# A change to a kernel

A Trainium2 kernel in Tile. Each change is traced through the code before it is run; then its result is given, and at the end why.

## The inputs

From the reference program:

~~~python
D_MODEL = 1024
BATCH = 1
SEQ = 256
DEPTH = 1
HEAD_DIM = 64
ATT_WIDTH = D_MODEL // 2
RWKV_WIDTH = D_MODEL - ATT_WIDTH
ATT_HEADS = ATT_WIDTH // HEAD_DIM
RWKV_HEADS = RWKV_WIDTH // HEAD_DIM
MIX_WIDTH = ATT_WIDTH + RWKV_WIDTH
DILATED_PATTERNS = ((128, 1), (512, 4), (2048, 16))
DECAY_LORA = 64
AAA_LORA = 64
GATE_LORA = 128
SHIFT_WIDTH = 3 * RWKV_WIDTH + DECAY_LORA + AAA_LORA + GATE_LORA
IN_WIDTH = 3 * ATT_WIDTH + SHIFT_WIDTH
PEER_N_KEYS = 128
PEER_N_EXPERTS = PEER_N_KEYS * PEER_N_KEYS
PEER_HEADS = 8
PEER_KEY_DIM = 256
PEER_TOPK = 16
PEER_TOKEN_BLOCK = 128
NORM_EPS = 1e-6
LNX_EPS = 64e-5
MASK_VALUE = -1e30
DEPTH_2 = 2
ROPE_THETA = 10000.0
GM_HEADS = D_MODEL // 2 // HEAD_DIM
GM_CHUNK = 128
NSA_HEADS = D_MODEL // 2 // HEAD_DIM
NSA_KV = NSA_HEADS // 4
NSA_HPG = NSA_HEADS // NSA_KV
CMP_LEN = 32
CMP_STRIDE = 16
SEL_BLOCK = 64
SEL_TOPN = 8
WINDOW = 512
Q_BLOCK = 128
POOL_WIDTH = D_MODEL // 2
POOL_WINDOWS = (2, 4, 8, 16)
S5_GROUP_CH = 16
def setup_inputs(seed=0):
    out = dict(first_inputs(seed))
    for name, value in second_inputs(seed + 1).items():
        if name != "x":
            out[name + "_2"] = value
    return out
def setup_inputs(seed=0):
    import zlib
    import numpy as np
    out = dict(_drawn_inputs(seed))
    spreads = {}
    factors = {'norm1_g': 2.911,
     'q_norm_g': 8.0,
     'k_norm_g': 8.0,
     'w_decay_up': 5.082,
     'k_k': 3.239,
     'lnx_g': 5.521,
     'lnx_b': 31.437,
     'norm2_g': 7.29}
    for name, (base, spread) in spreads.items():
        noise = np.random.default_rng([zlib.crc32(name.encode()), seed]).standard_normal(out[name].shape)
        drawn = base * np.exp(spread * noise) if base else spread * noise
        out[name] = __import__('jax').numpy.asarray(drawn.astype(out[name].dtype))
    for name, factor in factors.items():
        out[name] = (out[name] * factor).astype(out[name].dtype)
    return out
~~~

## The kernel

This version passes the check below. Parts that the changes do not touch are left out, as marked.

~~~python
import math
from contextlib import ExitStack
import numpy as np
import concourse.bass as bass
import concourse.tile as tile
from concourse import mybir
from concourse._compat import with_exitstack
from concourse.masks import make_identity
F = mybir.dt.float32
FR = mybir.dt.float32r
BF = mybir.dt.bfloat16
I32 = mybir.dt.int32
U32 = mybir.dt.uint32
AF = mybir.ActivationFunctionType
OP = mybir.AluOpType
# ... lines 16 to 24 left out
HALVES = slice(0, 64), slice(64, 128)
class K:
    def __init__(self, ctx, tc, a, out, dbg):
# ... lines 28 to 30 left out
        self.ps = ctx.enter_context(tc.tile_pool(reuse_waits="tile", name="ps", bufs=4, space=bass.MemoryType.PSUM))
# ... lines 32 to 34 left out
        self.zeroed = {}
# ... lines 36 to 38 left out
        self.ident = c.tile([128, 128], F, name="ident")
        make_identity(nc, self.ident)
        self.ones = c.tile([128, 128], FR, name="ones_r")
        nc.vector.tensor_scalar(self.ones, self.ident, 0.0, 1.0, op0=OP.mult, op1=OP.add)
        self.xT = c.tile([128, 8, T], F, name="xT")
        self.one = c.tile([128, 1], F, name="one")
# ... lines 45 to 49 left out
    def psum(self, shape, dt=F, tag="g", bufs=None):
        self.n += 1
        return self.ps.tile(shape, dt, name=f"{tag}{self.n}", tag=tag, bufs=bufs)
    def pw(self, shape):
        self.turn = (self.turn + 1) % 3
        return self.psum(shape, tag="o", bufs=2) if self.turn == 2 else self.psum(shape)
# ... lines 56 to 71 left out
    def split(self, v):
        nc = self.nc
        _, nk, n = v.shape
# ... lines 75 to 77 left out
        self.sub.tensor_tensor(l, v, h.bitcast(F), op=OP.subtract)
        return h, l
    def mm3(self, out, sh, sl, mh, ml, first, last):
# ... lines 81 to 83 left out
        nc.tensor.matmul(out, sl, mh, start=False, stop=last)
# ... lines 85 to 118 left out
        self.sub.tensor_tensor(l, sq, h.bitcast(F), op=OP.subtract)
# ... lines 120 to 152 left out
class Last:
# ... lines 154 to 159 left out
        self.sums = pool.tile([128, 2, 8], F, name="sums")
    def chunk(self, c):
        k, nc = self.k, self.k.nc
        n = slice(c * 128, (c + 1) * 128)
        p = k.psum([128, 2, 128])
        for t in range(2):
            nc.tensor.transpose(p[:, t], k.xT[:, c, t * 128:(t + 1) * 128], k.ident)
# ... lines 167 to 171 left out
        nc.vector.tensor_tensor(self.o[:, :, n], p, self.g[:, None, n].to_broadcast([128, 2, 128]), op=OP.mult)
    def done(self):
        k, nc, o = self.k, self.k.nc, self.o
        r = k.xs.tile([128, 2], F, name="r")
        nc.vector.tensor_reduce(r, self.sums, axis=AX.X, op=OP.add)
# ... lines 177 to 205 left out
        at = end = now
# ... lines 207 to 218 left out
def columns(k, pool, rows, name, eng):
    nc = k.nc
    n = sum(r for _, r in rows)
    v = pool.tile([128, 128], F, name=name + "r")
    nc.vector.memset(v, 0.0)
    at, where = 0, {}
# ... lines 225 to 229 left out
    k.tc.keep_in_program_order(nc.tensor.transpose(p, v, k.ident))
# ... lines 231 to 235 left out
def modulation(k, pool, px):
# ... lines 237 to 243 left out
    def on_pe(pe, meanwhile):
        p = k.psum([128, 512], tag="o", bufs=2)
        for c in range(8):
            r, v = k.load(a["ada_w"][0], c, 1, 0, 2048)
            for j in range(4):
                pe.matmul(p[32 * j:32 * j + 32, :], ct[:, c:c + 1].to_broadcast([128, 32]), v[:, 0, 512 * j:512 * j + 512],
# ... lines 250 to 252 left out
        with k.tc.high_priority(SOON):
# ... lines 254 to 256 left out
            for i in range(4):
                pe.transpose(q[:, i, :], s[:, i * 128:(i + 1) * 128], k.ident)
# ... lines 259 to 279 left out
def load_x(k, pool):
# ... lines 281 to 284 left out
    for c in range(8):
        p = k.psum([128, T])
        for t in range(2):
            nc.tensor.transpose(p[:, t * 128:(t + 1) * 128], xn[:, t, c * 128:(c + 1) * 128], k.ident)
        nc.any.tensor_copy(k.xT[:, c], p)
def modulated(k, pool, tmp, g, shift, scale, R):
    nc = k.nc
    with k.tc.high_priority(SOON):
        ac = tmp.tile([128, 8], F, name="ac")
        nc.vector.scalar_tensor_tensor(ac, scale, 1.0, g, op0=OP.add, op1=OP.mult)
        xh = pool.tile([128, 8, T], FR, name="xh")
        xl = pool.tile([128, 8, T], FR, name="xl")
        for c in range(8):
            m = tmp.tile([128, T], F, name="mh", bufs=2)
            nc.vector.scalar_tensor_tensor(m, k.xT[:, c], ac[:, c:c + 1], R, op0=OP.mult, op1=OP.mult)
            nc.scalar.activation(xh[:, c], m, AF.Identity, bias=shift[:, c:c + 1])
            nc.vector.scalar_tensor_tensor(xl[:, c], m, shift[:, c:c + 1], xh[:, c].bitcast(F),
                                           op0=OP.add, op1=OP.subtract)
    return xh, xl
def proj_t(k, w, xh, xl, n0, n, use, nk=8, k0=0):
    for _ in proj_t_steps(k, w, xh, xl, n0, n, use, nk, k0):
        pass
def proj_t_steps(k, w, xh, xl, n0, n, use, nk=8, k0=0):
    xh, xl = (x if callable(x) else (lambda c, x=x: x[:, c]) for x in (xh, xl))
    for b0 in range(0, n, 256):
        nb = min(256, n - b0)
        r, v = k.load(w, k0, nk, n0 + b0, nb)
        next(k.beside, None)
        for j in range(nb // 128):
            h, l = k.split(v[:, :, j * 128:(j + 1) * 128])
            p = k.psum([128, T])
            for c in range(nk):
                k.mm3(p, h[:, c], l[:, c], xh(k0 + c), xl(k0 + c), c == 0, c == nk - 1)
                if c % 4 == 3 or c == nk - 1:
                    yield
            use(b0 // 128 + j, p)
def proj_n(k, w, xh, xl, n0, n, use, nk=8):
    for _ in proj_n_steps(k, w, xh, xl, n0, n, use, nk):
        pass
def proj_n_steps(k, w, xh, xl, n0, n, use, nk=8):
    for b0 in range(0, n, 256):
        r, v = k.load(w, 0, nk, n0 + b0, 256)
        next(k.beside, None)
        ps = [k.psum([128, 256]) for t in range(2)]
        for k0 in range(0, nk, 4):
            h, l = k.split(v[:, k0:k0 + 4])
            for t in range(2):
                s = slice(t * 128, (t + 1) * 128)
                for c in range(k0, k0 + 4):
                    k.mm3(ps[t], xh[:, c, s], xl[:, c, s], h[:, c - k0], l[:, c - k0], c == 0, c == nk - 1)
                yield
        for t in range(2):
            use(t, b0, ps[t])
def rsqrt(k, new, p, scale, eps):
    nc = k.nc
    v, y, t = (new(x) for x in ("rsv", "rsy", "rst"))
    if scale is None:
        nc.vector.tensor_scalar(v, p, eps, None, op0=OP.max)
    else:
        nc.vector.tensor_scalar(v, p, scale, eps, op0=OP.mult, op1=OP.add)
    nc.scalar.activation(y, v, AF.Abs_reciprocal_sqrt)
    nc.vector.tensor_mul(t, y, y)
    nc.vector.scalar_tensor_tensor(t, t, -0.5, v, op0=OP.mult, op1=OP.mult)
    nc.vector.scalar_tensor_tensor(y, t, 1.5, y, op0=OP.add, op1=OP.mult)
    return y
def masks(k, keep, pool):
    nc = k.nc
    pi = pool.tile([128, 128], I32, name="pi")
    fi = pool.tile([128, 128], I32, name="fi")
    nc.gpsimd.iota(pi, pattern=[[0, 128]], base=0, channel_multiplier=1)
    nc.gpsimd.iota(fi, pattern=[[1, 128]], base=0, channel_multiplier=0)
    xi = pool.tile([128, 128], I32, name="xi")
# ... lines 357 to 379 stand in the diff
    nc.gpsimd.memset(k.selc, 0.0)
    for c in range(4):
        nc.gpsimd.memset(k.selc[0:64, c, 2 * c:2 * c + 1], 1.0)
        nc.gpsimd.memset(k.selc[64:128, c, 2 * c + 1:2 * c + 2], 1.0)
    k.selb = pool.tile([8, 4, 2, 64], F, name="selb")
    nc.gpsimd.memset(k.selb, 1.0)
    nc.gpsimd.affine_select(k.selb, k.selb, pattern=[[-2, 4], [-1, 2], [0, 64]], base=0, channel_multiplier=1,
                            compare_op=OP.is_equal, fill=0.0)
def head_sums(k, xs, out):
    for c in range(4):
        k.nc.tensor.matmul(out, k.selc[:, c], xs[:, c], start=c == 0, stop=c == 3)
def head_bcast(k, y, c, out, start=True, stop=True, **kw):
    k.nc.tensor.matmul(out, k.selb[:, c].rearrange("p a b -> p (a b)"), y, start=start, stop=stop, **kw)
def dilated_bias(k, keep, pool):
    nc = k.nc
    dl = pool.tile([128, 2, T], I32, name="dl")
    nc.gpsimd.iota(dl, pattern=[[128, 2], [-1, T]], base=0, channel_multiplier=1)
    df = keep.tile([128, 2, T], F, name="df")
    nc.vector.tensor_copy(df, dl)
    nc.scalar.activation(df, df, AF.Abs)
    cnt = pool.tile([128, 2, T], F, name="cnt")
    nc.vector.tensor_scalar(cnt, df, 64.0, None, op0=OP.is_le)
    mi = pool.tile([128, 2, T], I32, name="mi")
    for d in (4, 16):
        nc.vector.tensor_scalar(mi, dl, d - 1, None, op0=OP.bitwise_and)
        nc.vector.scalar_tensor_tensor(cnt, mi, 0.0, cnt, op0=OP.is_equal, op1=OP.add)
    lc = keep.tile([128, 2, T], F, name="lc")
    t = pool.tile([128, 2, T], F, name="lt")
    nc.vector.tensor_scalar(lc, cnt, 0.0, NEG, op0=OP.is_equal, op1=OP.mult)
    for c in (2, 3):
        nc.vector.tensor_scalar(t, cnt, float(c), math.log(c), op0=OP.is_equal, op1=OP.mult)
        nc.vector.tensor_tensor(lc, lc, t, op=OP.add)
    k.bias = df, lc
def dilated_attention(k, pool, qn, kn, vn, att, h):
    nc = k.nc
    df, lc = k.bias
    rows = slice(64 * (h % 2), 64 * (h % 2) + 64)
    slope = 2.0 ** (-(h + 1))
    b = pool.tile([128, 2, T], F, name="bias", bufs=1)
    nc.gpsimd.tensor_scalar(b, df, -slope, None, op0=OP.mult)
    nc.gpsimd.tensor_tensor(b, b, lc, op=OP.add)
    yield HOLD
    ps = k.pw([128, 2, T])
    for t in range(2):
        nc.tensor.matmul(ps[:, t], qn[h // 2][rows, t * 128:(t + 1) * 128], kn[h // 2][rows], start=True, stop=True)
    s = pool.tile([128, 2, T], F, name="sc")
    nc.vector.scalar_tensor_tensor(s, ps, 0.125, b, op0=OP.mult, op1=OP.add)
    yield HOLD
    m = pool.tile([128, 2], F, name="smx", bufs=4)
    nc.vector.tensor_reduce(m, s, axis=AX.X, op=OP.max)
    nc.vector.tensor_scalar(m, m, -1.0, None, op0=OP.mult)
    den = pool.tile([128, 2], F, name="sden", bufs=4)
    yield HOLD
    for t in range(2):
        nc.scalar.activation(s[:, t], s[:, t], AF.Exp, bias=m[:, t:t + 1], accum_out=den[:, t:t + 1])
    yield HOLD
    nc.vector.reciprocal(den, den)
    for t in range(2):
        nc.vector.tensor_scalar(s[:, t], s[:, t], den[:, t:t + 1], None, op0=OP.mult)
    yield HOLD
    p = k.pw([128, 2, T])
    for kt in range(2):
        for t in range(2):
            nc.tensor.transpose(p[:, kt, t * 128:(t + 1) * 128], s[:, t, kt * 128:(kt + 1) * 128], k.ident)
    pT = b
    nc.any.tensor_copy(pT, p)
    yield HOLD
    po = k.pw([128, T])
    for kt in range(2):
        nc.tensor.matmul(po[rows], vn[:, kt, h * 64:(h + 1) * 64], pT[:, kt], start=kt == 0, stop=kt == 1)
    nc.any.tensor_copy(att[rows, h // 2], po[rows])
# ... lines 451 to 461 left out
class Pair:
# ... lines 463 to 467 left out
    def t1(self, name):
        keep = name[:2] in ("vn", "na", "kd", "bo")
        return self.pool.tile([128, T], F, name=name + (str(self.q % 2) if keep else ""))
    def t2(self, name, shape):
        return self.pool.tile(shape, F, name=name + (str(self.q % 2) if name[:3] != "btk" else ""))
    def blocks(self, pool, name, shape):
        k = self.k
        if name not in k.zeroed:
            k.zeroed[name] = pool.tile(shape, F, name=name)
            k.nc.gpsimd.memset(k.zeroed[name], 0.0)
        return k.zeroed[name]
    def ymm(self, half, o, l, r, last=False):
        self.k.nc.tensor.matmul(o, l, r, start=half not in self.begun, stop=last, skip_group_check=True)
        self.begun.add(half)
    def prepare(self):
# ... lines 483 to 485 left out
        self.vn = self.t1("vn").rearrange("p (t x) -> p t x", t=2)
        p = k.pw([128, 2, 128])
        for t in range(2):
            nc.tensor.transpose(p[:, t], self.vT[:, t * 128:(t + 1) * 128], k.ident)
        nc.any.tensor_copy(self.vn, p)
        self.kd, self.ar, self.az, self.btk, self.nbk, self.na, self.cd = ([] for _ in range(7))
        for d in range(2):
            ag, ld = self.t1(f"ag{d}"), self.t1(f"ld{d}")
            ps = []
            for row in (64, 0):
                p = k.pw([128, T])
                nc.tensor.matmul(p, k.wda[row:row + 64, d, q * 128:(q + 1) * 128], th[row:row + 64], start=True, stop=True)
                ps.append(p)
            for o, p, w0 in ((ag, ps[0], k.ha0), (ld, ps[1], k.hw0)):
                nc.scalar.activation(o, p, AF.Tanh, bias=col(w0[:, 4 * d:]), scale=0.5)
            yield
            nc.vector.tensor_scalar(ag, ag, 0.5, 0.5, op0=OP.mult, op1=OP.add)
            e = -0.5 * math.exp(-0.5)
            nc.vector.tensor_scalar(ld, ld, e, e, op0=OP.mult, op1=OP.add)
            L = self.t1(f"L{d}")
            way = slice(None) if d == 0 else slice(None, None, -1)
            nc.vector.tensor_tensor_scan(L[:, way], k.reset, ld[:, way], 0.0, op0=OP.mult, op1=OP.add)
            kd = self.t1(f"kd{d}")
            nc.vector.tensor_scalar(kd, ag, col(V["k_a"]), col(k.ka1), op0=OP.mult, op1=OP.add)
            nc.vector.tensor_mul(kd, kd, self.kT)
            self.kd.append(kd)
            nc.vector.tensor_sub(ld, L, ld)
            nc.scalar.activation(ld, ld, AF.Exp)
            ep = self.t1(f"ep{d}")
            nc.scalar.activation(ep, L, AF.Exp)
            nc.scalar.activation(L, L, AF.Exp, scale=-1.0)
            ar = self.t2(f"ar{d}", [128, 2, 2, 128])
            v3 = lambda x: x.rearrange("p (a b) -> p a b", a=2)
            nc.vector.scalar_tensor_tensor(ar[:, :, 0], v3(self.kk), -1.0, v3(ld), op0=OP.mult, op1=OP.mult)
            nc.gpsimd.tensor_tensor(ar[:, :, 1], v3(self.rT), v3(ep), op=OP.mult)
            az = self.blocks(self.pool, f"az{d}", [128, 2, 2, 2, 128])
            for i, h in enumerate(HALVES):
                nc.scalar.activation(az[h, :, i], ar[h], AF.Copy)
            cd = self.pool.tile([128, 4], F, name="cd", bufs=6)
            nc.vector.tensor_copy(cd, ep.rearrange("p (n t) -> p n t", t=64)[:, :, 63 if d == 0 else 0])
            btk = self.t2(f"btk{d}", [128, 2, T])
            nc.vector.tensor_mul(ag, ag, self.kk)
            nc.vector.tensor_mul(btk[:, 0], ag, L)
            nc.vector.tensor_mul(btk[:, 1], kd, L)
            yield
            nbk = self.t2(f"nbk{d}", [128, 2, 2, 128])
            p = k.pw([128, 2, 2, 128])
            for x in range(2):
                for t in range(2):
                    nc.tensor.transpose(p[:, x, t], btk[:, x, t * 128:(t + 1) * 128], k.ident)
            nc.any.tensor_copy(nbk, p)
            na = self.t1(f"na{d}").rearrange("p (t x) -> p t x", t=2)
            p = k.pw([128, 2, 128])
            for t in range(2):
                nc.tensor.transpose(p[:, t], ar[:, t, 0], k.ident)
            nc.any.tensor_copy(na, p)
            yield
            for l, x in ((self.ar, ar), (self.az, az), (self.btk, btk), (self.nbk, nbk), (self.na, na), (self.cd, cd)):
                l.append(x)
        kb = self.kd[0]
        nc.gpsimd.tensor_tensor(kb, kb, self.kd[1], op=OP.add)
        nc.vector.scalar_tensor_tensor(kb, kb, col(k.rk2), self.rT, op0=OP.mult, op1=OP.mult)
        yield
        p = k.pw([128, T])
        nc.tensor.matmul(p, k.bm, kb, start=True, stop=True)
# ... lines 551 to 562 stand in the diff
            for c, r in enumerate(HALVES):
                n = slice(t * 128 + 64 * c, t * 128 + 64 * c + 64)
# ... lines 565 to 612 stand in the diff
            self.W[d] = pool.tile([128, 2, 2, 128], F, name=f"W{d}{self.q % 2}")
        p = k.pw([128, 2, 128])
        for i in range(2):
            s = slice(64 * i, 64 * i + 64)
            nc.tensor.matmul(p[:, 0, s], tt[:, i], z0[:, s], start=True, stop=True)
        for i in range(2):
            s = slice(64 * i, 64 * i + 64)
            nc.tensor.matmul(p[s, 1], self.na[d][:, t, s], tt[:, i], start=True, stop=True)
        nc.any.tensor_copy(self.W[d][:, t], p)
    def states(self):
        k, nc, pool, yp = self.k, self.k.nc, self.late, self.yp
        cur = [None, None]
        for step in range(4):
            for d in range(2):
                c = step if d == 0 else 3 - step
                t, r = c // 2, slice(64 * (c % 2), 64 * (c % 2) + 64)
                W, nbk, cd = self.W[d], self.nbk[d], self.cd[d]
                u = W[:, t, 0]
                if step:
                    p = k.pw([128, 128])
                    nc.tensor.matmul(p[r], W[:, t, 1, r], cur[d], start=True, stop=True)
                    self.ymm(0, yp[:, c * 64:(c + 1) * 64], cur[d], self.ar[d][:, t, 1, r])
                    nc.vector.tensor_add(u[r], u[r], p[r])
                    yield
                if step < 3:
                    p = k.pw([128, 128])
                    nc.tensor.matmul(p, nbk[r, 1, t], self.vn[r, t], start=True, stop=False)
                    nc.tensor.matmul(p, nbk[r, 0, t], u[r], start=False, stop=True)
                    sn = pool.tile([128, 128], F, name="sn", bufs=6)
                    if step:
                        st = pool.tile([128, 128], F, name="st", bufs=2)
                        nc.vector.tensor_add(st, cur[d], p)
                        p = st
                    nc.vector.scalar_tensor_tensor(sn, p, cd[:, c:c + 1], k.bm, op0=OP.mult, op1=OP.mult)
                    cur[d] = sn
                    yield
        for d in range(2):
            for t in range(2):
                for i in range(2):
                    r = slice(64 * i, 64 * i + 64)
                    self.ymm(i, yp[r, t * 128:(t + 1) * 128], self.W[d][:, t, 0, r], self.PB[d][t][:, i],
                             last=d == 1 and t == 1)
    def finish(self, out):
        k, nc, V, q = self.k, self.k.nc, self.k.V1, self.q
        col = lambda v: v[:, q:q + 1]
        y, sq = (self.late.tile([128, T], F, name=x) for x in ("y", "sq"))
        nc.any.tensor_copy(y, self.yp)
        yield
        p = k.pw([128, T])
        nc.tensor.matmul(p, k.bm, y, start=True, stop=True)
        nc.vector.scalar_tensor_tensor(y, p, -1.0 / 64, y, op0=OP.mult, op1=OP.add)
        nc.scalar.activation(sq, y, AF.Square)
        yield
        p = k.pw([128, T])
        nc.tensor.matmul(p, k.bm, sq, start=True, stop=True)
        rs = rsqrt(k, lambda x: sq if x == "rst" else self.late.tile([128, T], F, name=x), p, 1.0 / 64, 64e-5)
        nc.vector.scalar_tensor_tensor(y, y, col(V["lnx_g"]), rs, op0=OP.mult, op1=OP.mult)
        nc.vector.scalar_tensor_tensor(y, y, col(V["lnx_b"]), self.bon, op0=OP.add, op1=OP.add)
        yield
        p = k.pw([128, T])
        nc.tensor.matmul(p, k.gup[:, q * 128:(q + 1) * 128], self.lora[1], start=True, stop=True)
        nc.vector.tensor_mul(out, y, p)
        k.debug("rw", out, lambda o: o.rearrange("(c p) t -> p c t", p=128)[:, q])
def first_half(k):
    nc, a, tc = k.nc, k.a, k.tc
    with ExitStack() as es:
        k.raws(es)
        pool = es.enter_context(tc.tile_pool(reuse_waits="tile", name="pa", bufs=1))
        mix = [pool.tile([128, 4, T], F, name=x) for x in ("att", "rw")]
        early = ExitStack()
        px = early.enter_context(tc.tile_pool(reuse_waits="tile", name="px", bufs=1))
        k.mod, on_pe, on_dve = modulation(k, pool, px)
        mod = k.mod
        load_x(k, px)
        pe = Ordered(tc, nc.tensor)
        rms = Rms(k, px, pe, nc.vector)
        R = mix[0][:, 0]
        V1 = [(("n2", vec(a["norm2_g"][0])), 8),
              (("mp", vec(a["mu_prev"][0])), 14), (("mn", vec(a["mu_next"][0])), 14),
              (("w0", a["w_decay0"][0].rearrange("d (n p) -> (d n) p", p=128)), 8),
              (("a0", a["a_gate0"][0].rearrange("d (n p) -> (d n) p", p=128)), 8),
              (("k_k", vec(a["k_k"][0])), 4), (("k_a", vec(a["k_a"][0])), 4),
              (("r_k", a["r_k"][0].rearrange("(n h) e -> n (h e)", h=2)), 4),
              (("lnx_g", vec(a["lnx_g"][0])), 4), (("lnx_b", vec(a["lnx_b"][0])), 4)]
        for nm, key in (("qg", "q_norm_g"), ("kg", "k_norm_g")):
            V1.append(((nm, bass.AP(tensor=a[key].tensor, offset=a[key].offset, ap=[[0, 1], [0, 2], [1, 64]])), 1))
        def meanwhile():
            for c in range(8):
                rms.chunk(c)
            rms.done(R)
            masks(k, pool, px)
            dilated_bias(k, pool, px)
        on_pe(pe, meanwhile)
        k.V1 = columns(k, px, V1, "V1", nc.scalar)
        k.V2 = columns(k, px, [(("nw", a["norm_w_2"].rearrange("l j (n p) -> (l j n) p", p=128)), 48),
                               (("psc", vec(a["pool_scale_2"][0])), 4)], "V2", nc.scalar)
        V = k.V1
        early.close()
        by4 = lambda name: [pool.tile([128, T], F, name=f"{name}{c}", tag=f"{name}{c}") for c in range(4)]
        zr = [by4(f"zr{i}") for i in range(3)]
        lo = [pool.tile([128, T], F, name=f"lora{i}") for i in range(2)]
        w = a["w_in"][0]
        qk = [by4(f"qk{i}") for i in range(2)]
        vn = pool.tile([128, 2, 512], F, name="vna")
        kk = pool.tile([128, 4, T], F, name="kk")
        pr = es.enter_context(tc.tile_pool(reuse_waits="tile", name="pr", bufs=1))
        k.wda = pr.tile([128, 2, 512], F, name="wda")
        nc.scalar.dma_start(k.wda[0:64], a["w_decay_up"][0].rearrange("d r n -> r d n"))
        nc.scalar.dma_start(k.wda[64:128], a["a_gate_up"][0].rearrange("d r n -> r d n"))
        k.gup = pr.tile([128, 512], F, name="gup")
        nc.scalar.dma_start(k.gup, a["g_up"][0])
        pairs = [Pair(k, pr, q, zr, kk, lo) for q in range(4)]
        with ExitStack() as e2:
# ... lines 726 to 756 left out
            def between(steps):
                for n, _ in enumerate(steps):
# ... lines 759 to 763 left out
            between(proj_t_steps(k, w, hh, hl, 3072, 256, lambda c, p: token_shift(k, pz, p, 12 + c, mu, lo[c])))
            nc.scalar.activation(lo[0][0:64], lo[0][0:64], AF.Tanh)
            nc.scalar.activation(lo[1], lo[1], AF.Tanh, scale=0.5)
            nc.vector.tensor_scalar(lo[1], lo[1], 0.5, 0.5, op0=OP.mult, op1=OP.add)
# ... lines 768 to 784 left out
            between(proj_n_steps(k, w, hh, hl, 1024, 512, lambda t, b0, p: nc.any.tensor_copy(vn[:, t, b0:b0 + 256], p)))
            for x in beside:
                for _ in x:
                    pass
        with ExitStack() as e2:
# ... lines 790 to 792 left out
            first, last = [], []
            for q in range(4):
# ... lines 795 to 800 left out
                for d, t in ((0, 0), (1, 1), (0, 1), (1, 0)):
                    first.append((("s", q, d, t), pairs[q].start(d, t), ((("pre", q),) if q else ())
                                  + (((q - 1, d, t),) if q else ())))
                    last.append(((q, d, t), pairs[q].tile(d, t), (("s", q, d, t),)))
            heads = [(("att", h), dilated_attention(k, pt, qk[0], qk[1], vn, mix[0], h), (("att", h - 1),) if h else ())
# ... lines 806 to 826 left out
            weave(nc, ada + heads + first + last + outs + [("ow", last_weights(), ("oa", ("pre", 3)))])
# ... lines 828 to 832 left out
        for c in range(8):
            p = k.psum([128, T])
            n = slice(c * 128, (c + 1) * 128)
# ... lines 836 to 843 left out
        self.tc, self.engine = tc, engine
# ... lines 845 to 849 left out
        self.ap, self.at, self.names = ap, 0, {}
    def tile(self, shape, dt, name, bufs=1):
        n = math.prod(shape[1:])
        if name not in self.names:
            assert dt in (F, FR) and self.at + n * bufs <= self.ap.shape[1], (name, self.at)
            self.names[name] = [[self.ap[:, self.at + i * n:self.at + i * n + n] for i in range(bufs)], 0]
            self.at += n * bufs
        turns = self.names[name]
        v = turns[0][turns[1] % bufs][:shape[0]]
        turns[1] += 1
        v = v if dt == F else v.bitcast(dt)
        if len(shape) > 2:
            names = "abcd"[:len(shape) - 1]
            v = v.rearrange(f"p ({' '.join(names)}) -> p {' '.join(names)}", **dict(zip(names, shape[1:])))
        return v
def peer(k, then):
# ... lines 866 to 870 left out
    with ExitStack() as es:
# ... lines 872 to 891 left out
        for i, nm in enumerate(("peer_sub_keys1", "peer_sub_keys2")):
# ... lines 893 to 895 left out
            nc.tensor.transpose(p, skn, k.ident)
            nc.any.tensor_copy(sk[:, i], p)
# ... lines 898 to 913 left out
        def looked_up():
            if late:
                o, x = late.pop()
                V.tensor_reduce(o, x, axis=AX.X, op=OP.add)
        def topk(h, t, s):
# ... lines 919 to 926 left out
            V.tensor_tensor(cand, v[:, 0, :, None].to_broadcast([128, 16, 16]),
                                    v[:, 1, None, :].to_broadcast([128, 16, 16]), op=OP.add)
# ... lines 929 to 933 left out
            V.tensor_scalar(ij[:, 1], tp, 15, None, op0=OP.bitwise_and)
# ... lines 935 to 939 left out
            V.tensor_tensor(oh.rearrange("p i e n -> p (i e) n"),
                                    ijf.rearrange("p i e -> p (i e)")[:, :, None].to_broadcast([128, 32, 16]),
                                    i16[:, None, :].to_broadcast([128, 32, 16]), op=OP.is_equal)
            P.tensor_tensor(oh, oh, ixf[:, :, None, :].to_broadcast([128, 2, 16, 16]), op=OP.mult)
            late.append((nat[t][:, 0:2, h], oh))
            yield 1
        def gates(t):
# ... lines 947 to 950 left out
            V.tensor_tensor(g, g, m[:, :, None].to_broadcast([128, 8, 16]), op=OP.subtract)
            A.activation(g, g, AF.Exp)
            yield 2 * pace
            V.tensor_reduce(m, g, axis=AX.X, op=OP.add)
            V.reciprocal(m, m)
            V.tensor_tensor(g, g, m[:, :, None].to_broadcast([128, 8, 16]), op=OP.mult)
            yield 2 * pace
            p = k.psum([128, 3, 128])
            for i in range(3):
                nc.tensor.transpose(p[:, i], nat[t][:, i].rearrange("p h e -> p (h e)"), k.ident)
# ... lines 961 to 964 left out
        def spread(pool, first):
            i128 = k.psum([128, 128], tag="o", bufs=2)
            V.tensor_copy(i128, i128s)
            def ones(t0):
                b, g = (pool.tile([128, N, 128], F, name=f"one{i}", bufs=2) for i in range(2))
                for o, i in ((b, 0), (g, 1)):
                    V.tensor_tensor(o, i128[:, None, :].to_broadcast([128, N, 128]),
                                    pick[:, i, t0:t0 + N, None].to_broadcast([128, N, 128]), op=OP.is_equal)
# ... lines 973 to 1003 left out
        def prepare(j):
# ... lines 1005 to 1008 left out
            for b in (0, 512):
                s = slice(b, b + 512)
# ... lines 1011 to 1047 left out
        def use(c, p):
            q = arena.tile([128, T], F, name="qT", bufs=4)
            nc.any.tensor_copy(q, p)
# ... lines 1051 to 1054 left out
        for _ in proj_t_steps(k, a["peer_w_query"][0], hh, hl, 0, 2048, use):
# ... lines 1056 to 1071 left out
        G.append(es.enter_context(tc.tile_pool(reuse_waits="tile", name="ph", bufs=1)).tile([128, NB - NA, T], F, name="G1"))
# ... lines 1073 to 1087 left out
        yp = [k.psum([128, 2, T], tag=("o", "y")[i // 2], bufs=2) for i in range(4)]
# ... lines 1089 to 1092 left out
        def second(i):
# ... lines 1094 to 1100 left out
            for b, eng in ((0, nc.vector), (512, nc.gpsimd)):
                s = slice(b, b + 512)
# ... lines 1103 to 1109 left out
        for i in range(NB):
# ... lines 1111 to 1113 left out
            for c in range(8):
                o, s = yp[c // 2][:, c % 2], slice(c * 128, c * 128 + 128)
# ... lines 1116 to 1122 left out
    for c in range(8):
        nc.vector.scalar_tensor_tensor(k.xT[:, c], yp[c // 2][:, c % 2], mod[:, 40 + c:41 + c], k.xT[:, c],
# ... lines 1125 to 1127 left out
def ffn(k, l, j, then):
# ... lines 1129 to 1131 left out
    with tc.tile_pool(reuse_waits="tile", name="pf", bufs=1) as pool:
# ... lines 1133 to 1137 left out
        for b0 in range(0, NF, 2):
            vs = [k.load(w, 0, 8, b0 * 128, 256)[1] for w in (wg, wu)]
            for i in range(2):
                f = b0 + i
                ps = []
                for v in vs:
                    next(k.beside, None)
                    h, lo = k.split(v[:, :, i * 128:(i + 1) * 128])
                    p = k.psum([128, T])
                    for c in range(8):
                        k.mm3(p, h[:, c], lo[:, c], xh[:, c], xl[:, c], c == 0, c == 7)
                    ps.append(p)
                t1 = pool.tile([128, T], F, name="t1", bufs=2)
                R = norm.scale()
                nc.vector.tensor_mul(t1, ps[0], R)
                nc.scalar.activation(t1, t1, AF.Silu)
                nc.vector.tensor_mul(t1, t1, ps[1])
# ... lines 1155 to 1157 left out
        for d0 in range(0, 8, 2):
            po = [k.psum([128, T], tag="o", bufs=2) for _ in range(2)]
            for k0 in range(0, NF, 8):
# ... lines 1161 to 1163 left out
                for i in range(2):
                    h, lo = k.split(v[:, :, i * 128:(i + 1) * 128])
                    for c in range(nk):
                        k.mm3(po[i], h[:, c], lo[:, c], hh[:, k0 + c], hl[:, k0 + c], k0 + c == 0, k0 + c == NF - 1)
# ... lines 1168 to 1193 left out
def even_weights(k, E, pool, i):
    nc, a, pin = k.nc, k.a, k.tc.keep_in_program_order
    for x in range(2):
        for n in range(0, 16, 4):
            pin(nc.scalar.dma_start(E.w1[:, x, n:n + 4],
                                    a["nsa_cmp_w1_2"][i, x, n * 128:n * 128 + 512].rearrange("(l p) o -> p l o", p=128)))
            for _ in range(3):
# ... lines 1201 to 1222 left out
    nc.tensor.transpose(p, pen.rearrange("p a b -> p (a b)"), k.ident[0:64, 0:64])
    nc.any.tensor_copy(E.pe.rearrange("p a b -> p (a b)"), p)
    for q in range(2):
# ... lines 1226 to 1230 left out
        for h in range(4):
            nc.tensor.transpose(p[:, h], ws[:, h], k.ident)
        nc.any.tensor_copy(E.wsT[:, 4 * q:4 * q + 4], p)
    nc.gpsimd.affine_select(E.wsT, E.wsT, pattern=[[0, 8], [1, 128]], base=0, channel_multiplier=-1,
                            compare_op=OP.is_ge, fill=0.0)
def even_mixer(k, l, E, then):
# ... lines 1237 to 1241 left out
    with ExitStack() as es:
# ... lines 1243 to 1251 left out
        vn = pool.tile([128, 2, 2, 128], F, name="vn")
# ... lines 1253 to 1261 left out
        def spatial():
            v4 = vg.rearrange("p t (h e) -> p (t h) e", e=64)
            st = pool.tile([128, 2, 16], F, name="lnst")
            nc.vector.tensor_reduce(st[:, 0], v4, axis=AX.X, op=OP.add)
            nc.vector.tensor_scalar(st[:, 0], st[:, 0], 1.0 / 64, None, op0=OP.mult)
            nc.vector.tensor_tensor(v4, v4, st[:, 0, :, None].to_broadcast([128, 16, 64]), op=OP.subtract)
# ... lines 1268 to 1270 left out
            nc.vector.tensor_reduce(st[:, 1], sq, axis=AX.X, op=OP.add)
            rs = rsqrt(k, lambda n: pool.tile([128, 16], F, name=n), st[:, 1], 1.0 / 64, 1e-5)
            nc.vector.tensor_tensor(v4, v4, rs[:, :, None].to_broadcast([128, 16, 64]), op=OP.mult)
            for q in range(4):
# ... lines 1275 to 1278 left out
                for t in range(2):
                    for h in (2 * q, 2 * q + 1):
                        r = slice(64 * (h % 2), 64 * (h % 2) + 64)
# ... lines 1282 to 1288 left out
        def compress():
            for x in range(2):
# ... lines 1291 to 1296 left out
                if x == 0:
# ... lines 1298 to 1301 left out
                    nc.any.tensor_copy(kc, p)
# ... lines 1303 to 1308 left out
                else:
# ... lines 1310 to 1312 left out
                    nc.any.tensor_copy(vcn, p)
        pos = {}
        def head(h):
            g, q, way = h // 4, h // 2, h % WAYS
            r = slice(64 * (h % 2), 64 * (h % 2) + 64)
# ... lines 1318 to 1324 left out
            nc.vector.tensor_reduce(mx[:, 0], sc, axis=AX.X, op=OP.max)
# ... lines 1326 to 1335 left out
            for br, s in enumerate(ss):
                nc.vector.tensor_reduce(mx[:, 1 + br, 0:1], s[:, 0], axis=AX.X, op=OP.max)
# ... lines 1338 to 1341 left out
            for t in range(2):
                for b, s in enumerate(parts(t)):
# ... lines 1344 to 1349 left out
            for t in range(2):
                for b, s in enumerate(parts(t)):
# ... lines 1352 to 1354 left out
            for t in range(2):
                nc.tensor.transpose(p[0:15, t], sc[:, t], k.ident)
            pc = pool.tile([15, T], F, name=f"apc{way}")
            nc.any.tensor_copy(pc, p[0:15].rearrange("p a b -> p (a b)"))
            pT = []
            for br in range(2):
                p = k.pw([128, 3, 128])
                for b in range(3):
                    nc.tensor.transpose(p[:, b], ss[br][:, b], k.ident)
                x = pool.tile([128, 3, 128], F, name=f"apT{way}{br}")
                nc.any.tensor_copy(x, p)
# ... lines 1366 to 1370 left out
            nc.tensor.matmul(po[r], vcn[:, 64 * g:64 * g + 64], pc, start=True, stop=False, skip_group_check=True)
            gs = slice(64 * g, 64 * g + 64)
            for br in range(2):
                nc.tensor.matmul(po[r], vn[:, br, 0, gs], pT[br][:, 0:2].rearrange("p a b -> p (a b)"), start=False, stop=False,
                                 skip_group_check=True)
                nc.tensor.matmul(po[r, 128:256], vn[:, br, 1, gs], pT[br][:, 2], start=False, stop=br == 1,
# ... lines 1377 to 1389 left out
        def use_c(c, p):
            x = value(p)
            for g in range(2):
                r = slice(64 * g, 64 * g + 64)
                for b in range(2):
                    src = bass.AP(tensor=x.tensor, offset=x[r].offset + b, ap=[list(x[r].ap[0]), [2, 16], [16, 15]])
                    nc.vector.tensor_tensor(ce[64 * b:64 * b + 64, c, :, g], src,
                                            pe[r, c, b::2, None].to_broadcast([64, 16, 15]), op=OP.add)
        def use_kv(c, p):
# ... lines 1399 to 1405 left out
            else:
                pt = k.pw([128, 2, 128])
                for t in range(2):
                    nc.tensor.transpose(pt[:, t], x[:, t * 128:(t + 1) * 128], k.ident)
                nc.any.tensor_copy(vn[:, c // 2], pt)
        def use_g(c, p):
            x = value(p)
            pt = k.pw([128, 2, 128])
            for t in range(2):
                nc.tensor.transpose(pt[:, t], x[:, t * 128:(t + 1) * 128], k.ident)
# ... lines 1416 to 1441 left out
        for _ in out(4, k.norm):
            pass
    k.debug(f"xb{l}", k.xT, lambda o: o.rearrange("(c p) t -> p c t", p=128))
class S5:
    def __init__(self, pool):
        NP, C = 16, T // 4
        self.I = pool.tile([128, 2, NP, 128], F, name="s5I")
# ... lines 1449 to 1452 left out
def s5_weights(k, S, tmp, i):
    nc, a = k.nc, k.a
    NP, C = 16, T // 4
    E, rho = S.E, S.rho
    def t16(name, keep=tmp, dt=F):
        return keep.tile([128, NP], dt, name=name)
    rows = tmp.tile([NP, 4, 128], F, name="s5rows")
    for j, nm in enumerate(("s5_lam_re_2", "s5_lam_im_2")):
# ... lines 1461 to 1463 left out
    nc.gpsimd.tensor_copy(rows[:, 2].rearrange("j (g p) -> j g p", g=2), ld[:, :, None].to_broadcast([NP, 2, 64]))
# ... lines 1465 to 1468 left out
    for x, nm in enumerate(("s5_b_re_2", "s5_b_im_2")):
        nc.scalar.dma_start(B[:, x], a[nm][i].rearrange("(j g) p c -> (g p) j c", g=2))
    Cm = tmp.tile([128, 2, NP, 16], F, name="s5C")
    for _ in range(3):
        yield
    p = k.psum([128, 4, NP])
    for j in range(4):
        nc.tensor.transpose(p[:, j], rows[:, j], k.ident[0:NP, 0:NP])
    cols = tmp.tile([128, 4, NP], F, name="s5cols")
    nc.any.tensor_copy(cols, p)
# ... lines 1479 to 1485 left out
    def turn(dst, src, shift):
        n = t16("n" + dst.name if hasattr(dst, "name") else "nturn", dt=I32)
        f = t16("fturn")
        V.tensor_scalar(f, src, 1.0 / (2 * math.pi), shift / (2 * math.pi), op0=OP.mult, op1=OP.add)
        V.tensor_copy(n, f)
        V.tensor_copy(f, n)
        rest = 2 * math.pi
# ... lines 1493 to 1503 left out
        V.tensor_scalar(dst, dst, math.pi, -math.pi, op0=OP.min, op1=OP.max)
# ... lines 1505 to 1511 left out
    turn(r2, th, math.pi / 2)
    nc.scalar.activation(cs, r2, AF.Sin)
    yield
    pw = tmp.tile([128, 2, 5, NP], F, name="s5pw")
# ... lines 1516 to 1553 left out
    nc.gpsimd.tensor_copy(rho, r4[:, :, None].to_broadcast([128, NP, C]))
    nc.gpsimd.memset(rho[:, :, 0:1], 0.0)
    for x, nm in enumerate(("s5_c_re_2", "s5_c_im_2")):
        for c0 in range(0, 16, 8):
# ... lines 1558 to 1563 left out
            for c in range(8):
                nc.tensor.transpose(p[:, c], cn[:, c].rearrange("j g p -> j (g p)"), k.ident[0:NP, 0:NP])
            nc.any.tensor_copy(Cm[:, x, :, c0:c0 + 8].rearrange("p j c -> p c j"), p)
    bb = tmp.tile([128, 2, NP, 16], F, name="s5bb")
    tb = tmp.tile([128, NP, 16], F, name="s5tb")
    bc = lambda x: x[:, :, None].to_broadcast([128, NP, 16])
    cmul(bb[:, 0], bb[:, 1], B[:, 0], B[:, 1], bc(qr), bc(qi), tb, nc.gpsimd)
# ... lines 1571 to 1582 left out
    def blocks(dst, src, sign):
        for g in range(2):
            nc.scalar.activation(dst[:, :, :, g], src, AF.Copy, scale=own[:, sign, g:g + 1])
    for j0 in range(0, NP, Q):
        js = slice(j0, j0 + Q)
        yield
        pwb = lambda x, n0, n1: pw[:, x, n0:n1, js].rearrange("p n j -> p j n")[:, :, :, None].to_broadcast([128, Q, n1 - n0, 16])
        wide = lambda x, n: x[:, js, None, :].to_broadcast([128, Q, n, 16])
        for x in range(2):
            blocks(WB[:, x, :, None], bb[:, x, js, None], 0)
        cmul(cr, ci, wide(Cm[:, 0], 5), wide(Cm[:, 1], 5), pwb(0, 0, 5), pwb(1, 0, 5), ct, G)
        for x, c in enumerate((cr, ci)):
            blocks(WC[:, x], c[:, :, 0:4], x)
            blocks(S.WC[:, x, js], c[:, :, 1:5], x)
# ... lines 1597 to 1599 left out
        for x in range(2):
            blocks(WI[:, x], c4[x][:, :, ::-1], 0)
        yield
        for x in range(2):
            p = k.psum([128, Q, 128])
            for j in range(Q):
                nc.tensor.transpose(p[:, j], WI[:, x, j].rearrange("p a b c -> p (a b c)"), k.ident)
            nc.any.tensor_copy(S.I[:, x, js], p)
# ... lines 1608 to 1613 left out
        nc.any.tensor_copy(S.T[0:32, js], p)
        for j in range(j0, j0 + Q):
            V.scalar_tensor_tensor(S.T[0:32, j, 0:32], k.ident[0:32, 0:32], dcol[0:32, j:j + 1], S.T[0:32, j, 0:32],
                                   op0=OP.mult, op1=OP.add)
        yield
        for s in range(1, 4):
            nc.any.tensor_copy(S.T[32 * s:32 * s + 32, js, 32 * s:], S.T[0:32, js, 0:128 - 32 * s])
# ... lines 1621 to 1623 left out
    while n < C:
        yield
        b = [cur[:, x, :, None].to_broadcast([128, NP, n]) for x in range(2)]
# ... lines 1627 to 1632 left out
def odd_mixer(k, l, S, then):
    nc, a, tc = k.nc, k.a, k.tc
    I, Tm, WC, E, rho = S.I, S.T, S.WC, S.E, S.rho
    i = l // 2
    w = a["od_w_in_2"][i]
    NP, C = 16, T // 4
    with ExitStack() as es:
# ... lines 1640 to 1643 left out
        pw = pool.tile([128, 4, 128], F, name="poolw")
# ... lines 1645 to 1665 left out
        def scan():
            f = lambda x: x.rearrange("p j c -> p (j c)")
            for j0 in range(0, NP, 8):
                js = slice(j0, j0 + 8)
                hr_, hi_, gr_, gi_, t1_, t2_, C_, S_ = (x[:, js] for x in (hr, hi, gr, gi, t1, t2, E[:, 0], E[:, 1]))
                for x, h in enumerate((hr_, hi_)):
# ... lines 1672 to 1674 left out
                    nc.any.tensor_copy(h, p)
# ... lines 1676 to 1688 left out
                n = slice(0, C - 1)
                m = slice(1, C)
# ... lines 1691 to 1699 left out
            for c in range(4):
# ... lines 1701 to 1708 left out
                nc.any.tensor_copy(Y, p.rearrange("p j (t c) -> p t j c", t=4))
                yield
                p = k.pw([128, 4, C])
                for t in range(4):
                    nc.tensor.transpose(p[:, t], Y[:, t].rearrange("p a b -> p (a b)"), k.ident[0:64, 0:64])
# ... lines 1714 to 1717 left out
        def use_a(c, p):
            nc.any.tensor_copy(ab[:, c], p)
# ... lines 1720 to 1730 left out
        def means():
            cnt = pool.tile([128, T], F, name="cnt")
            nc.gpsimd.iota(cnt, pattern=[[1, T]], base=1, channel_multiplier=0, allow_small_or_imprecise_dtypes=True)
            for g, win in enumerate((2, 4, 8, 16)):
# ... lines 1735 to 1739 left out
                while n < win:
                    zs = pool.tile([128, 16 + T], F, name="zs", bufs=2)
                    lo = 16 - (win - 2 * n)
                    nc.gpsimd.tensor_tensor(zs[:, lo:], z[:, lo:], z[:, lo - n:16 + T - n], op=OP.add)
# ... lines 1744 to 1768 left out
        for _ in out(4, k.norm):
# ... lines 1770 to 1772 left out
def program(ctx, tc, a, out, dbg=None, parts=None):
# ... lines 1774 to 1777 left out
    with tc.tile_pool(reuse_waits="tile", name="ev", bufs=1) as pool:
# ... lines 1779 to 1781 left out
        for _ in k.beside:
            pass
        even_mixer(k, 0, E, norm(0, 2))
    with tc.tile_pool(reuse_waits="tile", name="s5", bufs=1) as ps5:
        S = S5(ps5)
        with tc.tile_pool(reuse_waits="tile", name="s5t", bufs=1) as tmp:
            k.beside = (None for _ in s5_weights(k, S, tmp, 0) for _ in range(2))
            ffn(k, 0, 1, norm(1, 0))
            ffn(k, 1, 0, norm(1, 1))
            for _ in k.beside:
# ... lines 1792 to 1834 left out
~~~

## The check

Each version is built for the chip and then run in the instruction-level simulator with its race detector on. The run must end, and the outputs must be finite and agree with the reference within bounds. A version can fail by a data race, a semaphore race, a deadlock, NaN or inf, wrong values, a read of memory that it has not written, or a refusal by the build. The simulator fills memory that was never written with NaN and refuses most reads of bytes that still belong to an earlier tile. Tile gives a tile its slot at its first write; tiles of one tag take their slots in the order in which the code first writes them, while other ready work may be reordered; a deadlock over slots is found when the kernel is built.

## Change 1, to the kernel above

~~~diff
--- before.py
+++ after.py
@@ -357,23 +357,31 @@
     nc.vector.tensor_tensor(xi, pi, fi, op=OP.bitwise_xor)
     xf = pool.tile([128, 128], F, name="xf")
     nc.vector.tensor_copy(xf, xi)
-    up = pool.tile([128, 128], F, name="up")
-    nc.vector.tensor_tensor(up, pi, fi, op=OP.is_lt)
-    lo = pool.tile([128, 128], F, name="lo")
-    nc.vector.tensor_tensor(lo, pi, fi, op=OP.is_gt)
-    m = keep.tile([128, 2, 8, 128], F, name="masks")
-    t = pool.tile([128, 128], F, name="mt")
+    k.bm = keep.tile([128, 128], F, name="bm")
+    nc.vector.tensor_scalar(k.bm, xf, 64.0, None, op0=OP.is_lt)
+    pc = pool.tile([128, 64], I32, name="pc")
+    nc.vector.tensor_scalar(pc, pi[:, 0:64], 63, None, op0=OP.bitwise_and)
+    fc = fi[:, 0:64]
+    xi, xf = xi[:, 0:64], xf[:, 0:64]
+    nc.vector.tensor_tensor(xi, pc, fc, op=OP.bitwise_xor)
+    nc.vector.tensor_copy(xf, xi)
+    up = pool.tile([128, 64], F, name="up")
+    nc.vector.tensor_tensor(up, pc, fc, op=OP.is_lt)
+    lo = pool.tile([128, 64], F, name="lo")
+    nc.vector.tensor_tensor(lo, pc, fc, op=OP.is_gt)
+    m = keep.tile([128, 2, 8, 64], F, name="masks")
+    k.unit = keep.tile([128, 64], F, name="unit")
+    nc.vector.tensor_tensor(k.unit, pc, fc, op=OP.is_equal)
+    t = pool.tile([128, 64], F, name="mt")
     for d, tri in enumerate((up, lo)):
-        nc.vector.scalar_tensor_tensor(m[:, d, 6], xf, 64.0, tri, op0=OP.is_lt, op1=OP.mult)
-        nc.vector.tensor_tensor(m[:, d, 7], m[:, d, 6], k.ident, op=OP.add)
+        nc.vector.tensor_copy(m[:, d, 6], tri)
+        nc.vector.tensor_tensor(m[:, d, 7], tri, k.unit, op=OP.add)
         for i in range(6):
             b = float(1 << i)
             nc.vector.scalar_tensor_tensor(t, xf, b, tri, op0=OP.is_ge, op1=OP.mult)
             nc.vector.scalar_tensor_tensor(m[:, d, i], xf, 2 * b, t, op0=OP.is_lt, op1=OP.mult)
-            nc.vector.tensor_tensor(m[:, d, i], m[:, d, i], k.ident, op=OP.add)
+            nc.vector.tensor_tensor(m[:, d, i], m[:, d, i], k.unit, op=OP.add)
     k.masks = m
-    k.bm = keep.tile([128, 128], F, name="bm")
-    nc.vector.tensor_scalar(k.bm, xf, 64.0, None, op0=OP.is_lt)
 def selectors(k, pool):
     nc = k.nc
     k.selc = pool.tile([128, 4, 8], F, name="selc")
@@ -551,12 +559,13 @@
         self.bon = self.t1("bon")
         nc.vector.tensor_mul(self.bon, self.vT, p)
         self.yp = None
-        self.W, self.PB = [None] * 2, [[None] * 2 for _ in range(2)]
+        self.W, self.PB, self.PA = [None] * 2, [[None] * 2 for _ in range(2)], [[None] * 2 for _ in range(2)]
     def start(self, d, t):
         k, nc, pool = self.k, self.k.nc, self.late
         up = k.masks[:, d]
         az, btk = self.az[d][:, t].rearrange("p i a t -> p (i a) t"), self.btk[d]
-        PR = self.blocks(pool, f"PR{d}{t}", [128, 2, 2, 2, 128])
+        self.PA[d][t] = PA = pool.tile([128, 2, 2, 64], F, name=f"PA{d}{t}")
+        PR = self.blocks(pool, f"PR{d}{t}", [128, 2, 2, 128])
         self.PB[d][t] = pool.tile([128, 2, 128], F, name=f"PB{d}{t}{self.q % 2}")
         ps = [k.pw([128, 2, 2, 64]) for _ in range(2)]
         for x in range(2):
@@ -565,48 +574,51 @@
                 nc.tensor.matmul(ps[x][r].rearrange("p i a t -> p (i a) t"), btk[:, x, n], az[:, :, r], start=True, stop=True)
         yield
         for x in range(2):
+            nc.vector.tensor_tensor(PA[:, x], ps[x][:, :, 0], up[:, 6, None].to_broadcast([128, 2, 64]), op=OP.mult)
+        for x in range(2):
             for r in HALVES:
-                nc.vector.tensor_tensor(PR[r, :, x, :, r], ps[x][r], up[r, None, 6:8, r].to_broadcast([64, 2, 2, 64]),
-                                        op=OP.mult)
-        nc.gpsimd.tensor_copy(self.PB[d][t], PR[:, :, 0, 1])
+                nc.vector.tensor_tensor(PR[r, x, :, r], ps[x][r, :, 1], up[r, 7, None].to_broadcast([64, 2, 64]), op=OP.mult)
+        nc.gpsimd.tensor_copy(self.PB[d][t], PR[:, 0])
     def tile(self, d, t):
         k, nc, pool = self.k, self.k.nc, self.late
         if self.yp is None:
             self.yp = k.psum([128, T], tag="y", bufs=2)
         m = k.masks
         up, lo = m[:, d], m[:, 1 - d]
-        bc = lambda x: x[:, None, :].to_broadcast([128, 2, 128])
-        PR = k.zeroed[f"PR{d}{t}"]
-        X = pool.tile([128, 2, 2, 128], F, name=f"X{d}{t}")
-        pp = pool.tile([128, 2, 128], F, name=f"PP{d}{t}")
-        MA = PR[:, :, 0, 0]
-        nc.gpsimd.tensor_tensor(MA, MA, bc(k.ident), op=OP.add)
+        bc = lambda x: x[:, None, :].to_broadcast([128, 2, 64])
+        PR, PA = k.zeroed[f"PR{d}{t}"], self.PA[d][t]
+        X = pool.tile([128, 2, 2, 64], F, name=f"X{d}{t}")
+        pp = pool.tile([128, 2, 64], F, name=f"PP{d}{t}")
+        tt = self.blocks(pool, f"TT{d}{t}", [128, 2, 128])
+        MA = PA[:, 0]
+        ic = [(i, r) for i in range(2) for r in HALVES]
+        nc.gpsimd.tensor_tensor(MA, MA, bc(k.unit), op=OP.add)
         nc.gpsimd.tensor_tensor(X[:, 0], MA, bc(up[:, 0]), op=OP.mult)
         yield
         nc.vector.transpose(X[:, 1], X[:, 0])
         for i in range(2):
             r = slice(64 * i, 64 * i + 64)
-            self.ymm(i, self.yp[r, t * 128:(t + 1) * 128], self.vn[:, t, r], PR[:, i, 1, 1])
+            self.ymm(i, self.yp[r, t * 128:(t + 1) * 128], self.vn[:, t, r], PR[:, 1, i])
         for lv in range(1, 6):
             yield
-            p = k.pw([128, 2, 128])
-            for i in range(2):
-                nc.tensor.matmul(p[:, i], MA[:, i], X[:, 1, i], start=True, stop=True)
+            p = k.pw([128, 2, 64])
+            for i, r in ic:
+                nc.tensor.matmul(p[r, i], MA[r, i], X[r, 1, i], start=True, stop=True)
             nc.vector.tensor_mul(pp, p, bc(lo[:, lv]))
             yield
-            p = k.pw([128, 2, 128])
-            for i in range(2):
-                nc.tensor.matmul(p[:, i], pp[:, i], X[:, 0, i], start=True, stop=True)
+            p = k.pw([128, 2, 64])
+            for i, r in ic:
+                nc.tensor.matmul(p[r, i], pp[r, i], X[r, 0, i], start=True, stop=True)
             if lv < 5:
                 nc.vector.transpose(X[:, 1], p)
-            nc.any.tensor_copy(X[:, 0], p)
+                nc.any.tensor_copy(X[:, 0], p)
+        for r in HALVES:
+            nc.any.tensor_copy(tt[r, :, r], p[r])
         yield
-        tt = X[:, 0]
-        z0 = pp.rearrange("p i t -> p (i t)")[:, 0:128]
+        z0 = pp.rearrange("p i t -> p (i t)")
         p = k.pw([128, 128])
-        for i in range(2):
-            s = slice(64 * i, 64 * i + 64)
-            nc.tensor.matmul(p[:, s], PR[:, i, 1, 0], self.vn[:, t, s], start=True, stop=True)
+        for i, r in ic:
+            nc.tensor.matmul(p[r, HALVES[i]], PA[r, 1, i], self.vn[r, t, HALVES[i]], start=True, stop=True)
         nc.any.tensor_copy(z0, p)
         yield
         if self.W[d] is None:
~~~

### Trace

1. Hunks in order.
 - `masks`: `k.bm` is computed earlier. `xi` and `xf` become 64-column slices. `pc`, `up`, `lo`, `t`, `m` and the new `k.unit` are 64 columns wide.
 - `prepare`: adds the table `self.PA`.
 - `start`: new tile `PA{d}{t}` [128,2,2,64]. `PR` drops to [128,2,2,128] with x first. The masked writes are split by a, and `PB` copies `PR[:, 0]`.
 - `tile`: `X` and `pp` become compact, and `TT{d}{t}` is a zeroed block tile. The level and z0 matmuls become 64x64 products over `ic`. The last level goes into `tt`, and `z0` views all of `pp`.

2. Is `k.bm` still right? It reads the 128-wide `xf` holding pi^fi before `xi, xf = xi[:, 0:64], xf[:, 0:64]` rebinds the names and `nc.vector.tensor_copy(xf, xi)` rewrites the bytes. Tile tracks write-after-read on the same tile. At partition 70: columns 64..127 give xor < 64 and columns 0..63 give >= 64. The values are unchanged.

3. Compact masks. `pc` is partition & 63: partition 0 gives 0, 70 gives 6, 127 gives 63. `bitwise_and` with an integer scalar on int32 is a Vector bit operation on raw bits, so it is exact. `fc` is 0..63. The old mask at (70, 64+j) compares 70 with 64+j, and the new one compares 6 with j, which agrees. The old `xf < 64` factor removed only the cross-chunk half, which no longer exists, so `tensor_copy(m[:, d, 6], tri)` is equivalent. `k.unit` stands at j == partition & 63 and is the folded identity. Level i=0 keeps xor 1, and i=5 keeps xor 32..63. All the bytes read (`pc`, `fc`, `xf`, `up`, `lo`, `k.unit`) are written above their reads. `k.unit` lives in `keep`, which is pool `pa`, and that pool is still open while the pairs run. Any reader of `k.masks` in omitted lines is not visible.

4. `start` shapes. `ps[x]` is [128, i, a, 64], filled by two matmuls (c=0 on partitions 0-63, c=1 on 64-127), so `ps[x][:, :, 0]` is fully written and is [128,2,64]. `up[:, 6, None]` is [128,1,64] broadcast to [128,2,64]. `PA[:, x]` is [128,2,64]. There is one PSUM input and one SBUF input, which is within the Vector engine's limit of one PSUM tensor input. For a=1, `PR[r, x, :, r]` is [64,2,64], `ps[x][r, :, 1]` is [64,2,64] and the mask is `up[r, 7, None]`. At r=64..127 all of these start at partition 64. Old `PR[:, i, x, 1]` therefore equals new `PR[:, x, i]`. `PB` from `PR[:, 0]` is [128, i, 128], the indexing that `states` uses as `self.PB[d][t][:, i]`. The off-diagonal halves of `PR` come from the memset in `blocks` and are never written again.

5. Could `PA` deadlock or be overwritten early? `PA00` for q=1 is first written in `start` of pair 1. Its entry depends on `(q - 1, d, t)`, which is `tile` of pair 0, whose last read of `PA` is the z0 matmul. All old readers are therefore emitted before the new first write, and no reader waits on the new tile. For q=0, `start` writes before `tile` reads, by the dependency `("s", q, d, t)`. `self.PA` is created beside `self.PB` in `prepare`, before either.

6. First trip in `tile`. `MA = PA[:, 0]` is x=0, a=0, the old `PR[:, :, 0, 0]` folded. GpSimd adds `k.unit`, and the SBUF operands are legal. `X[:, 0]` is MA times level 0, block diagonal in size 2. `nc.vector.transpose(X[:, 1], X[:, 0])` works on 32x32 blocks. Does folding move diagonal blocks? Chunk c, sub-block a sits at partitions 64c+32a, columns 32a of head i. It is one aligned 32x32 block, transposed in place. Blocks at (a, 1-a) are zero up to and including size-32 blocks, so nothing is misplaced.

7. Levels. For lv=1, `p[r, i]` = `MA[r, i]`^T `X[r, 1, i]`, K=64, M=64, N=64, and four products cover p [128,2,64]. The old 128-wide product was block diagonal in 64s, so each block matches. The mask `lo[:, lv]` is folded the same way. The second product uses `pp[r, i]` and `X[r, 0, i]`, and then both forms of X are refreshed. lv=3 does the same with size-8 inputs growing to 16. After lv=4 the blocks are 32 and the transpose is still whole. At lv=5 the result is 64-wide and no transpose is made. `p` goes to `tt[r, :, r]`, [64,2,64] on both sides, with no new `k.pw` between the matmul and the copies, so `p` still names that tile.

8. PSUM bits and row tiles. `(0, HALVES[0])` uses rows 0-63 and writes partitions 0-63. `(0, HALVES[1])` uses rows 64-127 and writes 64-127. The next pair returns to the same quadrants at other columns. `start=True` clears bits per bank and written quadrant; the earlier column's group is already complete, so no sum is lost. Is this a bank conflict between row tiles? In the Trainium skill the PSUM page quotes a vendor sentence that different row tiles may not access one bank at the same time. Its measured collision is for one bank and one 32-partition quadrant, and each bank in each partition is a separate RAM. Here every quadrant is fed by exactly one row tile, as `p[r, i], MA[r, i], X[r, 1, i]` shows. Under the bank-times-quadrant rule that is disjoint; under the plain per-bank sentence it is a residual risk.

9. Matmul operand legality. Both operands start at partition 0 or 64, and the outputs at 0 or 64. The skill's TensorE page lets row and column tiling compose. `vn[r, t, HALVES[i]]` is likewise at r.

10. z0. The old `PR[:, i, 1, 0]` is x=1, a=0, now `PA[r, 1, i]`, to which no unit is added. `p[r, HALVES[i]]` covers all 128x128. `pp` viewed as (i t) is 2*64 = 128 columns, matching `p`. The last reads of `pp` by lv=5 matmuls are tracked before the overwrite.

11. `TT`. First use: the memset is emitted before the two diagonal copies. Later pairs rewrite only the diagonal halves, so the off-diagonal stays zero. `tt[:, i]` as lhsT with K=128 and as rhs for `p[s, 1]` sees the same block-diagonal matrix as the old `X[:, 0]`. Pair q+1's copy waits for pair q's reads on the same tile.

12. The early y product uses `PR[:, 1, i]`, which is x=1, a=1, the old `PR[:, i, 1, 1]`. It is [128,128] with zero off-halves.

13. Space per (d, t): the old total is 4096+2048+1024 = 7168 bytes. The new one is PR 2048, PA 1024, X 1024, pp 512 and TT 1024, which is 5632. The masks shrink from 8 KiB to 4 KiB, against 256 bytes for `unit`. No growth.

14. Weighing. The folding preserves each value, every new tile is written before it is read, and the slot order holds. The riskiest new access is the pair of row tiles writing one PSUM bank in `p[r, i]`. It is closed by `for i, r in ic`, which ties each row tile to its own quadrants. The forecast is that the version passes.

Verdict before the run: it passes the check (chance of passing: 84 in 100).

### Result

The version passed the check. It also gave the right result on a Trainium2 chip.

## Why change 1 passed

A near version failed with a data race:

~~~text
PsumBankConflict: PSUM bank conflict (core 0): PE WRITE(y75_1635) and the earlier PE WRITE(y75_1635) both use PSUM bank 6, partitions 0-31, and nothing orders them: the earlier instruction is PE instruction #761 and engine PE is only synchronized with PE instructions through #750. PSUM collision: two Tensor Engine matmuls from different row tiles (stationary operands at SBUF partitions 0 and 64, tiling mode 64x64) write the same PSUM bank quadrant (partitions 0-63 and 0-63) without ordering. The PE array runs different row tiles of one tiling mode concurrently; on trn2 this is NRT error 1004 (PSUM_COLLISION) at 4 or more fp32 columns per matmul and silently wrong sums at 1-2 columns.
[cut]
~~~

From that version to this one (the hunks that bear on the fault; one other is left out):

~~~diff
--- before.py
+++ after.py
@@ -560,11 +560,12 @@
         nc.vector.tensor_mul(self.bon, self.vT, p)
         self.yp = None
-        self.W, self.PB, self.PR = [None] * 2, [[None] * 2 for _ in range(2)], [[None] * 2 for _ in range(2)]
+        self.W, self.PB, self.PA = [None] * 2, [[None] * 2 for _ in range(2)], [[None] * 2 for _ in range(2)]
     def start(self, d, t):
         k, nc, pool = self.k, self.k.nc, self.late
         up = k.masks[:, d]
         az, btk = self.az[d][:, t].rearrange("p i a t -> p (i a) t"), self.btk[d]
-        self.PR[d][t] = PR = pool.tile([128, 2, 2, 2, 64], F, name=f"PR{d}{t}")
-        self.PB[d][t] = pool.tile([128, 2, 64], F, name=f"PB{d}{t}{self.q % 2}")
+        self.PA[d][t] = PA = pool.tile([128, 2, 2, 64], F, name=f"PA{d}{t}")
+        PR = self.blocks(pool, f"PR{d}{t}", [128, 2, 2, 128])
+        self.PB[d][t] = pool.tile([128, 2, 128], F, name=f"PB{d}{t}{self.q % 2}")
         ps = [k.pw([128, 2, 2, 64]) for _ in range(2)]
         for x in range(2):
@@ -574,6 +575,9 @@
         yield
         for x in range(2):
-            nc.vector.tensor_tensor(PR[:, x], ps[x], up[:, None, 6:8].to_broadcast([128, 2, 2, 64]), op=OP.mult)
-        nc.gpsimd.tensor_copy(self.PB[d][t], PR[:, 0, :, 1])
+            nc.vector.tensor_tensor(PA[:, x], ps[x][:, :, 0], up[:, 6, None].to_broadcast([128, 2, 64]), op=OP.mult)
+        for x in range(2):
+            for r in HALVES:
+                nc.vector.tensor_tensor(PR[r, x, :, r], ps[x][r, :, 1], up[r, 7, None].to_broadcast([64, 2, 64]), op=OP.mult)
+        nc.gpsimd.tensor_copy(self.PB[d][t], PR[:, 0])
     def tile(self, d, t):
         k, nc, pool = self.k, self.k.nc, self.late
@@ -593,6 +598,6 @@
         nc.vector.transpose(X[:, 1], X[:, 0])
         for i in range(2):
-            for c, r in enumerate(HALVES):
-                self.ymm(i, self.yp[HALVES[i], t * 128 + 64 * c:t * 128 + 64 * c + 64], self.vn[r, t, HALVES[i]], PR[r, 1, i, 1])
+            r = slice(64 * i, 64 * i + 64)
+            self.ymm(i, self.yp[r, t * 128:(t + 1) * 128], self.vn[:, t, r], PR[:, 1, i])
         for lv in range(1, 6):
             yield
@@ -607,11 +612,12 @@
             if lv < 5:
                 nc.vector.transpose(X[:, 1], p)
-            nc.any.tensor_copy(X[:, 0], p)
+                nc.any.tensor_copy(X[:, 0], p)
+        for r in HALVES:
+            nc.any.tensor_copy(tt[r, :, r], p[r])
         yield
-        tt = X[:, 0]
         z0 = pp.rearrange("p i t -> p (i t)")
         p = k.pw([128, 128])
         for i, r in ic:
-            nc.tensor.matmul(p[r, HALVES[i]], PR[r, 1, i, 0], self.vn[r, t, HALVES[i]], start=True, stop=True)
+            nc.tensor.matmul(p[r, HALVES[i]], PA[r, 1, i], self.vn[r, t, HALVES[i]], start=True, stop=True)
         nc.any.tensor_copy(z0, p)
         yield
@@ -619,8 +625,10 @@
             self.W[d] = pool.tile([128, 2, 2, 128], F, name=f"W{d}{self.q % 2}")
         p = k.pw([128, 2, 128])
-        for i, r in ic:
-            nc.tensor.matmul(p[r, 0, HALVES[i]], tt[r, i], z0[r, HALVES[i]], start=True, stop=True)
-        for i, r in ic:
-            nc.tensor.matmul(p[HALVES[i], 1, r], self.na[d][r, t, HALVES[i]], tt[r, i], start=True, stop=True)
+        for i in range(2):
+            s = slice(64 * i, 64 * i + 64)
+            nc.tensor.matmul(p[:, 0, s], tt[:, i], z0[:, s], start=True, stop=True)
+        for i in range(2):
+            s = slice(64 * i, 64 * i + 64)
+            nc.tensor.matmul(p[s, 1], self.na[d][:, t, s], tt[:, i], start=True, stop=True)
         nc.any.tensor_copy(self.W[d][:, t], p)
     def states(self):
@@ -654,7 +662,7 @@
             for t in range(2):
                 for i in range(2):
-                    for c, r in enumerate(HALVES):
-                        self.ymm(i, yp[HALVES[i], t * 128 + 64 * c:t * 128 + 64 * c + 64], self.W[d][r, t, 0, HALVES[i]],
-                                 self.PB[d][t][r, i], last=d == 1 and t == 1 and c == 1)
+                    r = slice(64 * i, 64 * i + 64)
+                    self.ymm(i, yp[r, t * 128:(t + 1) * 128], self.W[d][:, t, 0, r], self.PB[d][t][:, i],
+                             last=d == 1 and t == 1)
     def finish(self, out):
         k, nc, V, q = self.k, self.k.nc, self.k.V1, self.q
~~~

The compact form leaves 64-row products, and the array runs row tiles concurrently. The easiest break is an output quadrant fed by two of them.

The near version did that in `tile`: for `i` = 0, both `self.vn[r, t, HALVES[i]]` operands, at partitions 0 and 64, wrote `self.yp[HALVES[i], ...]` on partitions 0-63. The message reports this pattern: `y75_1635`, bank 6, stationary operands at 0 and 64. It names no source line. The `tile` loop is the likely source; the near loop in `states` has the same form, and so does the near `p[HALVES[i], 1, r]` product in `tile`.

The passing version uses `self.ymm(i, self.yp[r, t * 128:(t + 1) * 128], self.vn[:, t, r], PR[:, 1, i])`, with all 128 rows. That and the 128-row `W` products need block-diagonal operands, so `PR` and `TT` come zeroed from `blocks`, only `[r, ..., r]` is written, and `PB` copies `PR[:, 0]`.

The remaining 64-row products in `tile` write `p[r, i]` or `p[r, HALVES[i]]` from rows `r`, so each quadrant has one row tile. The deciding rule, same bank and quadrant from different row tiles, is in the message and in the Trainium skill's PSUM page. That page also quotes a vendor sentence with no quadrant limit, which the passing code would break; its measured case is per quadrant.

The trace in hindsight. The forecast was right. Step 8 decided it: each quadrant in `p[r, i]` is fed by one row tile. Step 12 checked the shape and zeros of `PR[:, 1, i]` but did not say that the full 128-row contraction keeps two row tiles off `yp`, the hazard that the near run met; steps 9 and 11 likewise leave this unsaid for the `W` products. Step 8's residual doubt about the unqualified per-bank sentence is settled for the checker by the pass; the right result on a chip agrees with the per-quadrant reading for that run.

To carry over. When a zero-padded 128-row matmul is cut into 64-row products, list for every output the stationary start partition against the output quadrant. Products of one tiling mode whose stationary chunks start at partitions 0 and 64 and that write the same bank and quadrant, even at different columns, conflict unless they are ordered; the full contraction or outputs in different banks or quadrants also avoid it.
